# A change to a kernel

A Trainium2 kernel in Tile for eight cores. Each change is traced through the code before it is run; then its result is given, and at the end why.

## The inputs

From the reference program:

~~~python
D_MODEL = 1024
BATCH = 1
SEQ = 256
DEPTH = 1
DEC_BATCH = 1
DEC_SEQ = 512
PAST_LEN = 128
DIFF_HEADS = 4
DIFF_HEAD_DIM = 64
DIFF_WIDTH = DIFF_HEADS * 2 * DIFF_HEAD_DIM
NA_HEADS = 8
NA_HEAD_DIM = 64
NA_WIDTH = NA_HEADS * NA_HEAD_DIM
GRID_W = 64
NA_WIN_ROWS = 8
NA_WIN_COLS = 16
NA_QCB = NA_WIN_COLS
NA_KCB = 2 * NA_WIN_COLS
NA_NCB = GRID_W // NA_QCB
GATE_WIDTH = 2 * D_MODEL
IN_SPLITS = [DIFF_WIDTH, 2 * DIFF_WIDTH, 3 * DIFF_WIDTH, 3 * DIFF_WIDTH + NA_WIDTH, 3 * DIFF_WIDTH + 2 * NA_WIDTH, 3 * DIFF_WIDTH + 3 * NA_WIDTH]
IN_WIDTH = 3 * DIFF_WIDTH + 3 * NA_WIDTH + GATE_WIDTH
T5_BUCKETS = 32
T5_MAX_DIST = 128
Q_BLOCK = 128
N_EXPERTS = 16
EXPERT_FF = 2816
CAPACITY_FACTOR = 2
EPS = 1e-6
kernel_name = "hybrid_diffattn_natten_ec_encoder"
~~~

The reference program's inputs, by name, type and shape, before any split over the cores:

~~~text
x_prompt: bfloat16 [1, 256, 1024]
x_sample: bfloat16 [1, 512, 1024]
norm1_g: bfloat16 [1, 1024]
w_in: bfloat16 [1, 1024, 5120]
diff_q_norm: bfloat16 [1, 64]
diff_k_norm: bfloat16 [1, 64]
lambda_q1: bfloat16 [1, 64]
lambda_k1: bfloat16 [1, 64]
lambda_q2: bfloat16 [1, 64]
lambda_k2: bfloat16 [1, 64]
diff_subln_g: bfloat16 [1, 128]
rel_bias: bfloat16 [32, 4]
na_q_norm: bfloat16 [1, 64]
na_k_norm: bfloat16 [1, 64]
na_rpb: bfloat16 [1, 8, 15, 31]
w_branch_diff: bfloat16 [1, 512, 1024]
w_branch_na: bfloat16 [1, 512, 1024]
w_out: bfloat16 [1, 1024, 1024]
norm2_g: bfloat16 [1, 1024]
w_router: bfloat16 [1, 1024, 16]
w_expert_gate: bfloat16 [1, 16, 1024, 2816]
w_expert_up: bfloat16 [1, 16, 1024, 2816]
w_expert_down: bfloat16 [1, 16, 2816, 1024]
~~~

## The kernel

This version passes the check below. Parts that the changes do not touch are left out, as marked.

~~~python
import numpy as np
import ml_dtypes
import concourse.bass as bass
import concourse.tile as tile
from concourse import mybir
from concourse.libnrt import ArmIdentity
from concourse.replica_groups import get_dma_mask_from_physical
F32 = mybir.dt.float32
BF = mybir.dt.bfloat16
FH = mybir.dt.float16
I32 = mybir.dt.int32
ALU = mybir.AluOpType
ACTF = mybir.ActivationFunctionType
AX = mybir.AxisListType
PSUM = bass.MemoryType.PSUM
ALLG = [list(range(8))]
NEG = -1e30
EPS = 1e-6
NCELL = 37
CELL = 4096
DEPTH = 3
def input_shard_spec():
    al = ("core_a", "core_b", "hbm")
    return {
        "rel_bias": (None, ("core_a", "core_b")),
        "na_rpb": (None, al, None, None),
        "w_expert_gate": (None, al, None, None),
        "w_expert_up": (None, al, None, None),
        "w_expert_down": (None, al, None, None),
    }
def _t5_onehot():
    rel = np.arange(-511, 512)
    n = np.abs(rel)
    nf = np.maximum(n, 1).astype(np.float32)
    lg = np.log(nf / np.float32(8)) / np.float32(np.log(16.0)) * np.float32(8)
    large = np.minimum(8 + lg.astype(np.int32), 15)
    for e, b in ((8, 8), (16, 10), (32, 12), (64, 14)):
        large[n == e] = b
    bucket = np.where(rel > 0, 16, 0) + np.where(n < 8, n, large)
    oh = np.zeros((32, 1024), np.float32)
    oh[bucket, np.arange(1023)] = 1.0
    return oh
# ... lines 43 to 65 left out
def kernel(tc, ins, outs):
# ... lines 67 to 98 left out
    t5_d = nc.dram_tensor("t5_d", [1024], BF)
    na_d = nc.dram_tensor("na_d", [8, 63, 8], BF)
    na4_d = nc.dram_tensor("na4_d", [4, 127, 4], BF)
    from contextlib import ExitStack
    ctx = ExitStack()
    with ctx:
        ctx.enter_context(nc.allow_low_precision(reason="16-bit operands feed the PE"))
        ctx.enter_context(nc.allow_non_contiguous_dma(reason="small vectors and head slices"))
        X = ctx.enter_context(tc.tile_pool(name="mem", bufs=1, reuse_waits="tile"))
        PS = ctx.enter_context(tc.tile_pool(name="ps", bufs=1, space=PSUM))
        uid = [0]
        def T(shape, dt, name, off):
            uid[0] += 1
            return X.tile(shape, dt, name=f"{name}_{uid[0]}", offset=off)
        def nbytes(shape, dt):
            n = 4 if dt in (F32, I32) else 2
            for s in shape[1:]:
                n *= s
            return (n + 31) // 32 * 32
        class Bump:
            def __init__(self, start, end):
                self.o, self.end = start, end
            def __call__(self, shape, dt, name):
                t = T(shape, dt, name, self.take(nbytes(shape, dt)))
                return t
            def take(self, n):
                o = self.o
                self.o += (n + 31) // 32 * 32
                assert self.o <= self.end, (self.o, self.end)
                return o
        def pa(shape, dt=F32):
            return PS.tile(shape, dt, tag="pa", name="pa", bufs=3)
        def pb(shape, dt=F32):
            return PS.tile(shape, dt, tag="pb", name="pb", bufs=2)
        def pc(shape, dt=F32):
            return PS.tile(shape, dt, tag="pc", name="pc", bufs=3)
        S = [i * CELL for i in range(NCELL)]
        F = Bump(NCELL * CELL, 208 * 1024)
# ... lines 137 to 150 left out
        nhalf = F([128, 8], F32, "nhalf")
        lsum = F([128, 2], F32, "lsum")
        nlam = F([128, 1], F32, "nlam")
        wr = F([128, 8, 16], BF, "wr")
# ... lines 155 to 211 left out
        nc.scalar.dma_start(out=cst[:], in_=c_h[:, :])
        nc.gpsimd.dma_start(out=g1[:], in_=ins["norm1_g"][0].rearrange("(k p) -> p k", p=128))
        for t in (1, 2):
            for i in range(2):
                nc.sync.dma_start(out=xt3[t][:, i, :], in_=xsrc[t][:, :, i, :])
        nc.scalar.dma_start(out=rpb[:, 48:79], in_=ins["na_rpb"][0, 0])
        for h in range(2):
            for j in range(2):
                nc.sync.dma_start(out=wqk[:, :, h, j, :], in_=wj[:, :, 3 * h + j, bass.ds(pid * 64, 64)])
        nc.scalar.dma_start(out=naoh[:], in_=c_naoh[:, :])
        nc.scalar.dma_start(out=t5c[:], in_=ins["rel_bias"][:, :])
        nc.scalar.dma_start(out=t5oh[:], in_=oh_t5[:, :])
        for t in (0,):
# ... lines 225 to 231 left out
        for i, (a, b) in enumerate((("diff_q_norm", "na_q_norm"), ("diff_k_norm", "na_k_norm"))):
            nc.gpsimd.dma_start(out=gq[0:64, i : i + 1], in_=ins[a][0].unsqueeze(1))
            nc.gpsimd.dma_start(out=gq[64:128, i : i + 1], in_=ins[b][0].unsqueeze(1))
        for i, a in enumerate(("lambda_q1", "lambda_k1", "lambda_q2", "lambda_k2")):
            nc.gpsimd.dma_start(out=lamv[:, i, :], in_=ins[a][0:1, :].broadcast_to([128, 64]))
        m_ld = nc.sync.dma_start(out=mask[:], in_=c_mask[:, :].rearrange("p (t f) -> p t f", t=5))
        chain = []
        paced_last = []
        chain += [m_ld] * DEPTH
        def paced(out, in_):
            if paced_last:
                with tc.issue_after(paced_last[-1]):
                    d = nc.sync.dma_start(out=out, in_=in_)
            else:
                d = nc.sync.dma_start(out=out, in_=in_)
            paced_last.append(d.ins)
            if len(chain) >= DEPTH:
                tc.add_manual_dep(
                    d.ins, chain[-DEPTH].ins.name, mybir.DependencyInfo(mybir.DependencyClass.Sync, mybir.DependencyReason.DATA),
                    reason="pace",
                )
            chain.append(d)
        wgt = {}
        loads = []
        for e in range(2):
            for u in range(11):
                loads += [("gate", e, u), ("up", e, u)]
            loads += [("down", e, i) for i in range(12)]
        def load(idx):
            nm, e, i = loads[idx]
            cell = S[idx % NCELL]
            if nm == "down":
                q, f0 = i // 3, 8 * (i % 3)
                n = min(8, 22 - f0)
                t = T([128, n, 256], BF, "wd", cell)
                src = ins["w_expert_down"][0, e, f0 * 128 : (f0 + n) * 128, q * 256 : (q + 1) * 256].rearrange("(f p) c -> p f c", p=128)
            else:
                t = T([128, 8, 256], BF, "wg", cell)
                src = ins["w_expert_" + nm][0, e].rearrange("(k p) c -> p k c", p=128)[:, :, i * 256 : (i + 1) * 256]
            paced(t[:], src)
            wgt[nm, e, i] = t
        nc.vector.tensor_copy(out=idb[:], in_=idh)
# ... lines 274 to 283 left out
        st6 = sml([128, 2, 6, 3], BF, "st6")
        rxp = sml([128, 4], F32, "rxp")
        o_nm = [sml.take(32) for _ in range(4)]
        o_den = [sml.take(32) for _ in range(4)]
        def bias_rows():
            pn = pb([127, 80])
            nc.tensor.matmul(pn[:], lhsT=rpb[:], rhs=naoh[:], start=True, stop=True)
            nc.vector.tensor_copy(out=nar[:], in_=pn[:])
# ... lines 292 to 299 left out
            for h in range(2):
                pt = pb([1, 512])
                nc.tensor.matmul(pt[:], lhsT=t5c[:], rhs=t5oh[:, h * 512 : (h + 1) * 512], start=True, stop=True)
                nc.scalar.copy(out=t5row[:, h * 512 : (h + 1) * 512], in_=pt[:])
            nc.scalar.dma_start(out=t5_d[:].unsqueeze(0), in_=t5row[:])
        def transpose_x(t):
            pt = pc([128, 8, 128], BF)
            for k in range(8):
                nc.tensor.transpose(pt[:, k, :], x_tok[t][:, k * 128 : (k + 1) * 128], idb[:])
            if t in (3, 4, 0):
                nc.vector.tensor_copy(out=xT[:, :, t * 128 : (t + 1) * 128], in_=pt[:])
            else:
                nc.scalar.copy(out=xT[:, :, t * 128 : (t + 1) * 128], in_=pt[:])
        def warm(rhs, n, pool=None):
            lhs = idh if rhs.shape[0] == 128 else idh[0 : rhs.shape[0], 0:128]
            pw = (pool or pb)([128, 512])
            m = rhs.shape[1]
            for _ in range(n):
                nc.tensor.matmul(pw[:, 0:m], lhsT=lhs, rhs=rhs, start=True, stop=True)
# ... lines 319 to 334 left out
        for t in (2, 3, 4, 5):
            nc.scalar.activation(junk[:], x_tok[t], ACTF.Square, accum_out=ssx[:, t : t + 1])
        for t in (0, 1):
            nc.vector.scalar_tensor_tensor(
# ... lines 339 to 351 left out
        for w in range(2):
# ... lines 353 to 356 left out
            nc.vector.tensor_tensor(out=p3[:, :, 2], in0=r1, in1=p3[:, :, 1], op=ALU.subtract)
            pt = pc([3, 768], BF)
            for t in range(6):
                nc.tensor.transpose(pt[:, t * 128 : (t + 1) * 128], p3[:, t, :], idb[:])
            row = T([3, 768], BF, "row", o_SMr - 1568 if w else o_ye + 2048)
            nc.vector.tensor_copy(out=row[:], in_=pt[:])
            rowt.append(row)
        rowe, rowr = rowt
        HB = Bump(o_hR, o_hR + 16384)
        hq = [HB([128, 768], FH, "hq") for _ in range(2)]
        lq = [HB([128, 768], FH, "lq") for _ in range(2)]
        hk = HB([128, 768], FH, "hk")
        lk = HB([128, 768], FH, "lk")
        halves = (slice(0, 64), slice(64, 128))
        for t in (hq, lq):
            for h in range(2):
                nc.vector.memset(t[h][halves[1 - h], :], 0.0)
        vv = HB([128, 6, 256], FH, "vv")
        vo = HB([128, 3, 128], FH, "vo")
        nB = HB([128, 5, 256], BF, "nB")
        tB = T([128, 560], BF, "tB", o_ye)
        tBp = T([128, 288], BF, "tBp", o_ye + 1120)
        for t, sh in enumerate((0, -8, -16)):
            nc.gpsimd.dma_start(out=nB[:, t, :], in_=bass.AP(na_d, (sh + 16) * 8, [[8, 16], [504, 8], [1, 256]]))
        for t in range(2):
            nc.gpsimd.dma_start(out=nB[:, 3 + t, :], in_=bass.AP(na4_d, (32 - 32 * t) * 4, [[4, 32], [508, 4], [1, 256]]))
        nc.scalar.dma_start(out=tB[:], in_=bass.AP(t5_d, 0, [[1, 16], [64, 8], [1, 560]]))
        last_b = nc.scalar.dma_start(out=tBp[:], in_=bass.AP(t5_d, 256, [[1, 32], [64, 4], [1, 288]]))
        nc.gpsimd.tensor_tensor(out=nB[:], in0=nB[:], in1=mask[:], op=ALU.add)
        nc.sync.dma_start(out=xo[0:32, :], in_=x_p[0].rearrange("(r c) d -> c r d", c=64)[bass.ds(pid * 8, 8)])
        nc.sync.dma_start(out=xo[32:96, :], in_=x_s[0].rearrange("(r c) d -> c r d", c=64)[bass.ds(pid * 8, 8)])
        nc.sync.dma_start(out=g2b[:], in_=ins["norm2_g"][0:1, :].broadcast_to([96, 1024]))
        nc.gpsimd.dma_start(out=gsub[:], in_=ins["diff_subln_g"][0].unsqueeze(1))
        nc.gpsimd.dma_start(out=wr[:], in_=ins["w_router"][0].rearrange("(k p) e -> p k e", p=128))
        nc.gpsimd.dma_start(out=selt[:], in_=c_sel[bass.ds(pid, 1), :, :].rearrange("a p (t f) -> (a p) t f", t=4))
        nc.vector.tensor_copy(out=gqf[:], in_=gq[:])
        nc.vector.tensor_scalar(out=gqf[:, 0:1], in0=gqf[:, 0:1], scalar1=0.125, scalar2=None, op0=ALU.mult)
        nc.vector.tensor_scalar(out=gsf[:], in0=gsub[:], scalar1=0.8, scalar2=None, op0=ALU.mult)
        nc.gpsimd.tensor_tensor(out=lprod[:], in0=lamv[:, 0::2, :], in1=lamv[:, 1::2, :], op=ALU.mult)
        nc.vector.tensor_reduce(out=lsum[:], in_=lprod[:], axis=AX.X, op=ALU.add)
        for w, nm in ((wbd, "w_branch_diff"), (wbn, "w_branch_na")):
            wbv = ins[nm][0].rearrange("(k p) c -> p k c", p=128)
            for k in range(0, 4, 2):
                paced(w[:, k : k + 2, :], wbv[:, k : k + 2, :])
        wov = ins["w_out"][0].rearrange("(k p) c -> p k c", p=128)
        for k in range(0, 8, 2):
            paced(wo[:, k : k + 2, :], wov[:, k : k + 2, :])
        for i in range(17):
            load(i)
        for k in range(0, 8, 4):
            nc.gpsimd.tensor_tensor(
                out=whg[:, k : k + 4, :], in0=wraw[:, k : k + 4, 448:704],
                in1=g1f[:, 0, k : k + 4].unsqueeze(2).broadcast_to([128, 4, 256]), op=ALU.mult,
            )
        o_work = S[24]
        sq = T([128, 3, 512], F32, "sq", o_work)
        rs2_ = T([128, 2, 512], F32, "rs", o_work + 6144)
        qf2_ = T([128, 2, 512], F32, "qf", o_work + 10240)
        rs = [rs2_[:, 0, :], rs2_[:, 1, :], T([128, 512], F32, "rsp", o_work + 15360)[:]]
        qf = [qf2_[:, 0, :], qf2_[:, 1, :], T([128, 512], F32, "qfp", o_work + 17408)[:]]
        pq = [None] * 3
        pss = [None] * 3
        def project(dst, g, a, b):
            for i, (wt, k) in enumerate([(wt, k) for wt in (whi, wlo) for k in range(8)]):
                nc.tensor.matmul(
                    dst, lhsT=wt[:, k, g * 128 : (g + 1) * 128], rhs=xT[:, k, a:b], start=(i == 0), stop=(i == 15),
                )
        def sums(dst, src, a, b):
            nc.tensor.matmul(dst, lhsT=onesblk[:], rhs=src, start=True, stop=False)
            nc.tensor.matmul(dst, lhsT=one3[:], rhs=rowe[:, a:b], start=False, stop=True)
        def own_half(out, pv, r):
            nc.vector.scalar_tensor_tensor(
                out=out.rearrange("p (a c) -> p a c", a=2), in0=pv.unsqueeze(1).broadcast_to([128, 2, 64]), scalar=r,
                in1=corec[:, 1:3].unsqueeze(2).broadcast_to([128, 2, 64]), op0=ALU.mult, op1=ALU.mult,
            )
        def vproj(ti):
            pv = pc([128, 192])
            for k in range(8):
                nc.tensor.matmul(pv[:], lhsT=xT[:, k, ti * 128 : (ti + 1) * 128], rhs=whi[:, k, 256:448], start=(k == 0), stop=(k == 7))
            def ev():
                nc.scalar.activation(vv[:, ti, 0:128], pv[:, 0:128], ACTF.Copy, scale=rx[:, ti : ti + 1])
                own_half(vv[:, ti, 128:256], pv[:, 128:192], rx[:, ti : ti + 1])
            return ev
        def rms(i):
            nc.scalar.activation(rs[i], pss[i][:], ACTF.Ln)
            return nc.scalar.activation(rs[i], rs[i], ACTF.Exp, scale=-0.5)
        def scaled(i):
            for g in (i,) if i < 2 else range(2):
                c2 = slice(0, 512) if i < 2 else slice(g * 256, (g + 1) * 256)
                nc.vector.scalar_tensor_tensor(
                    out=qf[i][:, c2], in0=pq[i][:, c2], scalar=gqf[:, g : g + 1], in1=rs[i][:, c2], op0=ALU.mult, op1=ALU.mult
                )
        def split_q(h, cs, f):
            r = halves[h]
            fr, hr, lr = (a.rearrange("p (b t) -> p b t", t=128) for a in (f[r], hq[h][r, cs], lq[h][r, cs]))
            nc.scalar.copy(out=hr[:, :, ::-1], in_=fr)
            nc.vector.tensor_tensor(out=lr[:, :, ::-1], in0=fr, in1=hr[:, :, ::-1], op=ALU.subtract)
        def split_k(cs, f):
            nc.scalar.copy(out=hk[:, cs], in_=f)
            nc.vector.tensor_tensor(out=lk[:, cs], in0=f, in1=hk[:, cs], op=ALU.subtract)
        ET = mybir.EngineType
        with tc.manual_schedule(engines={ET.PE}):
            for g in range(2):
                pq[g] = pa([128, 512])
                project(pq[g][:], g, 256, 768)
                nc.scalar.activation(sq[:, g, :], pq[g][:], ACTF.Square)
            pq[2] = pa([128, 512])
            project(pq[2][:, 0:256], 0, 0, 256)
            pr1 = pb([128, 4])
            for i in range(3):
                t0 = 320 + 128 * i
                nc.tensor.matmul(pr1[:, i : i + 1], lhsT=rowr[:, t0 : t0 + 128], rhs=one3[:, 0:1], start=True, stop=True)
            nc.vector.tensor_copy(out=rxp[:, 0:3], in_=pr1[:, 0:3])
            rxb = T([128, 768], F32, "rxb", o_he1 + 2560)
            for a, b in ((0, 256), (256, 768)):
                pt = pc([128, 512])
                nc.tensor.matmul(pt[:, 0 : b - a], lhsT=one3[:], rhs=rowr[:, a:b], start=True, stop=True)
                nc.vector.tensor_copy(out=rxb[:, a:b], in_=pt[:, 0 : b - a])
            pss[0] = pc([128, 512])
            sums(pss[0][:], sq[:, 0, :], 256, 768)
            pss[1] = pc([128, 512])
            sums(pss[1][:], sq[:, 1, :], 256, 768)
            project(pq[2][:, 256:512], 1, 0, 256)
            rms(0)
            rms(1)
            nc.scalar.activation(sq[:, 2, :], pq[2][:], ACTF.Square)
            scaled(0)
            scaled(1)
            split_q(0, slice(256, 768), qf[0])
            split_k(slice(256, 768), qf[1])
            pss[2] = pc([128, 512])
            for g in range(2):
                sums(pss[2][:, g * 256 : (g + 1) * 256], sq[:, 2, g * 256 : (g + 1) * 256], 0, 256)
            o3 = rms(2)
            with tc.issue_after(o3.ins):
                nc.scalar.activation(lsum[:], lsum[:], ACTF.Exp)
            split_q(1, slice(256, 768), qf[0])
        def vodd(i):
            t0 = 320 + 128 * i
            pv = pc([128, 64])
            for k in range(8):
                nc.tensor.matmul(pv[:], lhsT=xT[:, k, t0 : t0 + 128], rhs=whi[:, k, 384:448], start=(k == 0), stop=(k == 7))
            return lambda: own_half(vo[:, i, :], pv[:], rxp[:, i : i + 1])
        gS = T([128, 8, 2, 96], FH, "gS", S[23])
        AB = Bump(o_work, S[29])
        o_pr = [AB.take(1024) for _ in range(4)]
        o_pTn = [AB.take(512) for _ in range(4)]
        pT_s = None
        o_pTs = AB.take(4096)
        o_pTp = AB.take(1024)
        pT_s = T([128, 4, 512], FH, "pTs", o_pTs)
        pT_p = T([128, 2, 256], FH, "pTp", o_pTp)
        gt0 = AB.take(4096)
        dl, nl = 0, 1
        units = []
        for i in range(4):
            units.append(dict(
                rows=dl, q=256 + 128 * i, k=(256, 768), dst=pT_s[:, :, i * 128 : (i + 1) * 128],
                bias=tB[:, 48 - 16 * i : 560 - 16 * i].rearrange("p (r c) -> p c r", r=8), pv="ds" if i == 3 else None,
            ))
        jobs = [(256 + 128 * j, 256 + 8 * k0, bi, k0) for j, (k0, bi) in enumerate(((0, 0), (8, 1), (24, 1), (32, 2)))]
        ns = []
        for q0, k0, bi, kk in jobs:
            if kk in (8, 24):
                vt = [vo[:, (kk - 8) // 16, :], vo[:, (kk - 8) // 16 + 1, :]]
            else:
                vt = [vv[:, 2 + kk // 16, 128:256], vv[:, 3 + kk // 16, 128:256]]
            ns.append(dict(rows=nl, q=q0, k=(k0, k0 + 256), bias=nB[:, bi, :], vt=vt, pv="n"))
        npr = []
        for i in range(2):
            npr.append(dict(rows=nl, q=128 * i, k=(0, 256), bias=nB[:, 3 + i, :], vt=[vv[:, 0, 128:256], vv[:, 1, 128:256]], pv="n"))
        dp = []
        for i in range(2):
            dp.append(dict(
                rows=dl, q=128 * i, k=(0, 256), dst=pT_p[:, :, i * 128 : (i + 1) * 128],
                bias=tBp[:, 32 - 32 * i : 288 - 32 * i].rearrange("p (r c) -> p c r", r=4), pv="dp" if i == 1 else None,
            ))
        units = [units[0], units[1], ns[0], units[2], ns[1], units[3], ns[2], dp[0], ns[3], dp[1], npr[0], npr[1]]
        def scores(u, i):
            n = u["k"][1] - u["k"][0]
            sc = pa([128, 512])
            r, ks, qs = u["rows"], slice(*u["k"]), slice(u["q"], u["q"] + 128)
            nc.tensor.matmul(sc[:, 0:n], lhsT=hq[r][:, qs], rhs=hk[:, ks], start=True, stop=False)
            nc.tensor.matmul(sc[:, 0:n], lhsT=lq[r][:, qs], rhs=hk[:, ks], start=False, stop=False)
            nc.tensor.matmul(sc[:, 0:n], lhsT=hq[r][:, qs], rhs=lk[:, ks], start=False, stop=True)
            u["sc"], u["n"] = sc, n
        def peak(u, i):
            n, sc = u["n"], u["sc"]
            nm = T([128, 1], F32, "nm", o_nm[i % 4])
            den = T([128, 1], F32, "den", o_den[i % 4])
            pr = T([128, 512], FH, "pr", o_pr[i % 4])
            b = u["bias"]
            sv = sc[:, 0:n] if len(b.shape) == 2 else sc[:, 0:n].rearrange("p (c r) -> p c r", r=b.shape[2])
            nc.vector.tensor_tensor_reduce(
                out=sv, in0=sv, in1=b, scale=-1.0, scalar=3e38, op0=ALU.add, op1=ALU.min, accum_out=nm[:]
            )
            u["pr"], u["den"], u["nm"] = pr, den, nm
        def expo(u, i):
            n, sc, pr, den, nm = u["n"], u["sc"], u["pr"], u["den"], u["nm"]
            nc.scalar.activation(pr[:, 0:n], sc[:, 0:n], ACTF.Exp, bias=nm[:], scale=-1.0, accum_out=den[:])
        def norm(u, i):
            n, pr, den = u["n"], u["pr"], u["den"]
            nc.vector.reciprocal(out=den[:], in_=den[:])
            nc.vector.tensor_scalar(out=pr[:, 0:n], in0=pr[:, 0:n], scalar1=den[:], scalar2=None, op0=ALU.mult)
        def transp(u, i):
            n, pr = u["n"], u["pr"]
            pt = pb([128, 4, 128], FH)
            for j in range(n // 128):
                nc.tensor.transpose(pt[:, j, :], pr[:, j * 128 : (j + 1) * 128], idh)
            u["pt"] = pt
        def copy_pt(u, i):
            n, pt = u["n"], u["pt"]
            if "dst" in u:
                dst = u["dst"]
            else:
                pTn = T([128, 2, 128], FH, "pTn", o_pTn[i % 4])
                dst = pTn[:]
            if i % 2:
                nc.vector.tensor_copy(out=dst, in_=pt[:, 0 : n // 128, ::-1])
            else:
                nc.scalar.copy(out=dst, in_=pt[:, 0 : n // 128, ::-1])
            u["pT"] = dst
        def attend(u, i):
            if u["pv"] == "n":
                py = pc([128, 128])
                for j in range(2):
                    nc.tensor.matmul(py[:], lhsT=u["vt"][j], rhs=u["pT"][:, j, :], start=(j == 0), stop=(j == 1))
                q0 = u["q"]
                if q0 < 256:
                    od, o = oS[:, q0 // 32 : q0 // 32 + 4, 1, 0:32], 4
                else:
                    od, o = oS[:, (q0 - 256) // 64 : (q0 - 256) // 64 + 2, 1, 32:96], 2
                u["ev"] = lambda: nc.vector.tensor_copy(out=od, in_=py[:].rearrange("p (o i) -> p o i", o=o))
            elif u["pv"] is not None:
                src, vt0, nt = (pT_s, 2, 4) if u["pv"] == "ds" else (pT_p, 0, 2)
                po = pc([128, 512])
                m = nt * 128
                for j in range(nt):
                    nc.tensor.matmul(po[:, 0:m], lhsT=vv[:, vt0 + j, 0:128], rhs=src[:, j, :], start=(j == 0), stop=(j == nt - 1))
                od = oS[:, :, 0, 0:32] if nt == 2 else oS[:, :, 0, 32:96]
                u["ev"] = lambda: nc.scalar.copy(out=od, in_=po[:, 0:m].rearrange("p (o t) -> p o t", o=8))
        def gate(g, a):
            pg = pc([128, 256])
            for k in range(8):
                nc.tensor.matmul(
                    pg[:], lhsT=whg[:, k, g * 128 : (g + 1) * 128], rhs=xT[:, k, a : a + 256], start=(k == 0), stop=(k == 7),
                )
            def ev():
                gt = T([128, 256], F32, "gt", gt0 + 1024 * (2 * g + a // 256 % 2))
                nc.vector.tensor_tensor(out=gt[:], in0=pg[:], in1=rxb[:, a : a + 256], op=ALU.mult)
                if a == 0:
                    dst, o = gS[:, :, g, 0:32], 8
                else:
                    dst, o = gS[:, a // 64 - 4 : a // 64, g, 32:96], 4
                return nc.scalar.activation(dst, gt[:].rearrange("p (o t) -> p o t", o=o), ACTF.Tanh, scale=0.5)
            return ev
        fill = {
            0: lambda: vproj(2), 1: lambda: vproj(3), 2: lambda: vproj(4), 3: lambda: vproj(5), 4: lambda: vodd(0),
            5: lambda: vodd(1), 6: lambda: vodd(2), 7: lambda: vproj(0), 8: lambda: vproj(1),
        }
        for i, (g, a) in enumerate(((0, 0), (1, 0), (0, 256), (1, 256), (0, 512), (1, 512))):
            fill[9 + i] = lambda g=g, a=a: gate(g, a)
        nu = len(units)
        fev = {}
        with tc.manual_schedule(engines={ET.PE, ET.DVE, ET.Activation}):
            for i in range(nu + 4):
                if i < nu:
                    scores(units[i], i)
                    peak(units[i], i)
                if 2 <= i < nu + 2:
                    transp(units[i - 2], i - 2)
                if i - 1 in fev:
                    last_t = fev.pop(i - 1)()
                if 1 <= i <= nu:
                    norm(units[i - 1], i - 1)
                if 2 <= i < nu + 2:
                    copy_pt(units[i - 2], i - 2)
                if 3 <= i < nu + 3 and "ev" in units[i - 3]:
                    units[i - 3]["ev"]()
                if i < nu:
                    expo(units[i], i)
                if i in fill:
                    fev[i] = fill[i]()
                if i == 2:
                    scaled(2)
                if i == 3:
                    for h in range(2):
                        split_q(h, slice(0, 256), qf[2][:, 0:256])
                    split_k(slice(0, 256), qf[2][:, 256:512])
                if i == 6:
                    nc.vector.tensor_scalar(
                        out=nlam[:], in0=lsum[:, 1:2], scalar1=lsum[:, 0:1], scalar2=-0.2, op0=ALU.subtract, op1=ALU.add
                    )
                if 2 <= i < nu + 2:
                    attend(units[i - 2], i - 2)
        with tc.issue_after(last_t.ins):
            nc.scalar.preload_act_table_set("natural_log_exp_and_others")
        load(17)
        def fl(t):
            return t[:].rearrange("p a b c -> p (a b c)") if len(t.shape) == 4 else t[:].rearrange("p a b -> p (a b)")
        A2A = dict(rearrange="R p (S f) -> S p (R f)", sizes={"f": 192})
        AG = dict(repeat="R p f -> S p R f")
        with tc.collective(replica_groups=ALLG, shared_outs=[fl(oR), fl(gR)], sems=2) as cc:
            s0, s1 = cc.sems
            i0 = cc.remote_dma_broadcast_einops(fl(oR), fl(oS), remote_sem=s0, **A2A)
            cc.wait_inc(s0, i0, acquire=[fl(oR)])
            i1 = cc.remote_dma_broadcast_einops(fl(gR), fl(gS), remote_sem=s1, **A2A)
            cc.wait_inc(s1, i1, acquire=[fl(gR)])
            chain += [cc.triggers[0]] * DEPTH
        load(18)
        chain += [last_t] * DEPTH
        for i in range(19, 27):
            load(i)
        M = Bump(o_he0, o_he0 + 4224 + 6144 + 1600 + 3072 + 4096)
        am = M([128, 4, 96], F32, "am")
        yN = M([128, 4, 96], FH, "yN")
        asq = M([128, 4, 96], BF, "asq")
        rsa = M([128, 4, 96], F32, "rsa")
        yD = M([128, 4, 96], FH, "yD")
        mT = M([128, 8, 96], FH, "mT")
        mt = [M([128, 4, 96], F32, "mt") for _ in range(4)]
        nc.vector.scalar_tensor_tensor(out=am[:], in0=oR[:, 1::2, 0, :], scalar=nlam[:], in1=oR[:, 0::2, 0, :], op0=ALU.mult, op1=ALU.add)
        nc.vector.tensor_tensor(out=asq[:], in0=am[:], in1=am[:], op=ALU.mult)
        nc.vector.tensor_tensor(out=yN[:], in0=oR[:, 0::2, 1, :], in1=oR[:, 1::2, 1, :], op=ALU.add)
        pss_ = pb([128, 384])
        nc.tensor.matmul(pss_[:], lhsT=onesbf[:], rhs=asq[:].rearrange("p a b -> p (a b)"), start=True, stop=True)
        rsaf = rsa[:].rearrange("p a b -> p (a b)")
        nc.scalar.activation(rsaf, pss_[:], ACTF.Ln, scale=1.0 / 128, bias=epst[:])
        nc.scalar.activation(rsaf, rsaf, ACTF.Exp, scale=-0.5)
        nc.vector.scalar_tensor_tensor(out=yD[:], in0=am[:], scalar=gsf[:], in1=rsa[:], op0=ALU.mult, op1=ALU.mult)
        bns, bds = [], []
        for h in range(2):
            bn = pa([128, 4, 96])
            bns.append(bn)
            for c in range(4):
                cc_ = slice((h * 4 + c) * 128, (h * 4 + c + 1) * 128)
                for k in range(4):
                    nc.tensor.matmul(bn[:, c, :], lhsT=wbn[:, k, cc_], rhs=yN[:, k, :], start=(k == 0), stop=(k == 3))
            nc.vector.scalar_tensor_tensor(
                out=mt[2 * h][:], in0=gR[:, 4 + 2 * h : 6 + 2 * h, :, :].rearrange("p a b c -> p (a b) c"), scalar=1.0, in1=bn[:],
# ... lines 697 to 699 left out
        for h in range(2):
            bd = pc([128, 4, 96])
            for c in range(4):
                cc_ = slice((h * 4 + c) * 128, (h * 4 + c + 1) * 128)
                for k in range(4):
                    nc.tensor.matmul(bd[:, c, :], lhsT=wbd[:, k, cc_], rhs=yD[:, k, :], start=(k == 0), stop=(k == 3))
# ... lines 706 to 716 left out
        warm(yD[:].rearrange("p a b -> p (a b)"), 7, pa)
        px = [pb([96, 512]), pb([96, 512])]
        for kh in range(2):
            for h in range(2):
                for k in range(4 * kh, 4 * kh + 4):
                    tp = nc.tensor.matmul(px[h][:], lhsT=mT[:, k, :], rhs=wo[:, k, h * 512 : (h + 1) * 512], start=(k == 0), stop=(k == 7))
        with tc.issue_after(tp.ins):
            warm(mT[:, 0:5, :].rearrange("p a b -> p (a b)"), 8, pa)
        for h in range(2):
            hc = slice(h * 512, (h + 1) * 512)
            nc.vector.scalar_tensor_tensor(out=x2[:, hc], in0=px[h][:], scalar=0.5, in1=xo[:, hc], op0=ALU.mult, op1=ALU.add)
            junk2 = T([96, 512], BF, "junk2", o_he0 + 1024 * h)
            nc.scalar.activation(junk2[:], x2[:, hc], ACTF.Square, scale=1.0 / 32, accum_out=ss2[:, h : h + 1])
        for h in range(2):
            hc = slice(h * 512, (h + 1) * 512)
            (nc.gpsimd, nc.vector)[h].tensor_tensor(out=xg[:, hc], in0=x2[:, hc], in1=g2b[:, hc], op=ALU.mult)
        nc.vector.tensor_scalar(out=ms2[:], in0=ss2[:, 0:1], scalar1=ss2[:, 1:2], scalar2=EPS, op0=ALU.add, op1=ALU.add)
        nc.gpsimd.tensor_tensor(out=rs2[:], in0=ms2[:], in1=nhalf[0:96, 0:1], op=ALU.pow)
        nc.vector.tensor_scalar(out=hS[:, 0:512], in0=xg[:, 0:512], scalar1=rs2[:], scalar2=None, op0=ALU.mult)
        nc.scalar.activation(hS[:, 512:1024], xg[:, 512:1024], ACTF.Copy, scale=rs2[:])
        hR = T([96, 2, 8, 512], FH, "hR", o_hR)
        hT = M([128, 8, 96], FH, "hT")
        for h in range(2):
            pt = pc([128, 4, 96], FH)
            for k in range(4):
                nc.tensor.transpose(pt[:, k, :], hS[:, (h * 4 + k) * 128 : (h * 4 + k + 1) * 128], idh[0:96, 0:96])
            if h == 0:
                nc.scalar.copy(out=hT[:, 0:4, :], in_=pt[:])
            else:
                nc.vector.tensor_copy(out=hT[:, 4:8, :], in_=pt[:])
        pl = pa([96, 16])
        for k in range(8):
            tl = nc.tensor.matmul(pl[:], lhsT=hT[:, k, :], rhs=wr[:, k, :], start=(k == 0), stop=(k == 7))
        with tc.issue_after(tl.ins):
            warm(hT[:, 0:5, :].rearrange("p a b -> p (a b)"), 4)
        nm = sm2([96, 1], F32, "nm2")
# ... lines 753 to 757 left out
        nc.vector.tensor_reduce(out=nm[:], in_=pl[:], axis=AX.X, op=ALU.max, negate=True)
        last_x = nc.scalar.activation(aff[:], pl[:], ACTF.Exp, bias=nm[:], accum_out=den[:])
        with tc.issue_after(last_x.ins):
            nc.scalar.activation(ss2[:, 0:1], nhalf[0:96, 0:1], ACTF.Silu)
        nc.vector.reciprocal(out=den[:], in_=den[:])
        nc.vector.tensor_scalar(out=aff[:], in0=aff[:], scalar1=den[:], scalar2=1e-30, op0=ALU.mult, op1=ALU.max)
# ... lines 764 to 772 left out
        tk = nc.tensor.transpose(pk[:], k3[:].rearrange("p a b -> p (a b)"), idb[0:96, 0:96])
        with tc.issue_after(tk.ins):
            warm(hT[:, 0:5, :].rearrange("p a b -> p (a b)"), 3)
        nc.vector.tensor_copy(out=kS[:], in_=pk[:])
        with tc.collective(replica_groups=ALLG, shared_outs=[hR[:], kR[:]], sems=3) as cc:
            s0, s1, s2 = cc.sems
            i0 = cc.remote_dma_broadcast_einops(hR[:, 0, :, :], hS[:, 0:512], remote_sem=s0, **AG)
# ... lines 780 to 792 left out
        with tc.manual_schedule(engines={ET.PE}):
            pkc = pb([96, 8, 2])
            for r in range(8):
                nc.tensor.matmul(pkc[:, r, :], lhsT=kR[:, r, :], rhs=selt[:, 0::2, 0], start=True, stop=True)
            rows = []
            for j in range(2):
# ... lines 799 to 801 left out
                nc.tensor.matmul(pr[:, 0:256], lhsT=selt[:, 2 * j, :], rhs=kR[:, :, 0:32], start=False, stop=True)
                rows.append(pr)
            sm3 = Bump(o_small, o_small + 1024)
            kc = sm3([96, 8, 2], F32, "kc")
# ... lines 806 to 809 left out
            OH = T([96, 8, 2, 96], FH, "OH", o_he1)
            GW = T([96, 8, 2, 96], BF, "GW", o_he1 + 3072)
            for r in range(8):
                for j in range(2):
# ... lines 814 to 820 left out
                    else:
                        ja = T([96, 512], BF, "ja", o_ye + 1024)
                        nc.scalar.activation(ja[:], rows[j][:], ACTF.Sign, bias=nkc[:, r, j : j + 1], accum_out=rank[:, r, j : j + 1])
                        io = iot2
                    (nc.gpsimd if r % 2 and j else nc.vector).tensor_scalar(out=OH[:, r, j, :], in0=io, scalar1=rank[:, r, j : j + 1], scalar2=None, op0=ALU.is_equal)
            xe = T([128, 8, 192], FH, "xe", o_gR)
            px6 = [pc([128, 2, 192]) for _ in range(3)] + [pb([128, 2, 192]) for _ in range(2)] + [pa([128, 2, 192])]
            def pick(k, r):
                nc.tensor.matmul(
                    px6[k % 6][:, k // 6, :], lhsT=hR[:, k // 4, r, (k % 4) * 128 : (k % 4 + 1) * 128],
                    rhs=OH[:, r, :, :].rearrange("p a b -> p (a b)"), start=(r == 0), stop=(r == 7),
                )
# ... lines 833 to 847 left out
        SM = T([96, 8, 2, 96], BF, "SM", o_oR)
        SMr = T([96, 8, 2, 96], BF, "SMr", o_SMr)
        def scatter_mats():
            for j in range(2):
                pt = pb([96, 8, 96], BF)
                for r in range(8):
                    nc.tensor.transpose(pt[:, r, :], GW[:, r, j, :], idb[0:96, 0:96])
                nc.vector.tensor_copy(out=SM[:, :, j, :], in_=pt[:])
            with tc.collective(replica_groups=ALLG, shared_outs=[fl(SMr)], sems=1) as cc:
                (rv,) = cc.sems
                inc = cc.remote_dma_broadcast_einops(fl(SMr), fl(SM), remote_sem=rv, **A2A)
                cc.wait_inc(rv, inc, acquire=[fl(SMr)])
# ... lines 860 to 867 left out
        for e in range(2):
            nsem = 0
            he = T([128, 22, 96], BF, "he", (o_he0, o_he1)[e])
            for u in range(11):
                pg = pa([128, 2, 2, 96])
                for f in range(2):
                    for w, nm_ in enumerate(("gate", "up")):
                        for k in range(8):
                            nc.tensor.matmul(
# ... lines 877 to 879 left out
                sl = T([128, 2, 96], F32, "sl", o_sl + 800 * (u % 2))
                nc.scalar.activation(sl[:], pg[:, 0, :, :], ACTF.Silu)
                nc.vector.tensor_tensor(out=he[:, 2 * u : 2 * u + 2, :], in0=sl[:], in1=pg[:, 1, :, :], op=ALU.mult)
                if e == 0 and u == 2:
                    scatter_mats()
            ye = T([96, 4, 256], BF, "ye", o_ye + 2048 * e)
            yT = {}
            def down(q):
                py = pb([128, 2, 96])
                for c in range(2):
                    for f in range(22):
                        nc.tensor.matmul(
                            py[:, c, :], lhsT=wgt["down", e, 3 * q + f // 8][:, f % 8, c * 128 : (c + 1) * 128], rhs=he[:, f, :],
                            start=(f == 0), stop=(f == 21),
                        )
                yT[q] = T([128, 2, 96], BF, "yT", o_yT + 384 * (q % 2))
                nc.vector.tensor_copy(out=yT[q][:], in_=py[:])
            def stream(q, mid):
                py = pb([96, 256])
                for f in range(22):
                    nc.tensor.matmul(
                        py[:], lhsT=he[:, f, :], rhs=wgt["down", e, 3 * q + f // 8][:, f % 8, :], start=(f == 0), stop=(f == 21),
                    )
                    if f == 7:
                        mid()
                nc.vector.tensor_copy(out=ye[:, q, :], in_=py[:])
            def turn(q):
                pt = pc([96, 256], BF)
                for c in range(2):
                    nc.tensor.transpose(pt[:, c * 128 : (c + 1) * 128], yT[q][:, c, :], idb[:])
                nc.scalar.copy(out=ye[:, q, :], in_=pt[:])
            def combine(q):
                acc = pc([96, 256])
                for r in range(8):
                    nc.tensor.matmul(acc[:], lhsT=SMr[:, r, e, :], rhs=yeR[e][:, q, r, :], start=(r == 0), stop=(r == 7))
                qs = slice(q * 256, (q + 1) * 256)
                nc.vector.tensor_tensor(out=x2[:, qs] if e == 0 else fS[:, q, :], in0=acc[:], in1=x2[:, qs], op=ALU.add)
            def send(dst, src, q):
                inc = cc.remote_dma_broadcast_einops(dst[:, q, :, :], src[:, q, :], remote_sem=cc.sems[nsem], **AG)
                cc.wait_inc(cc.sems[nsem], inc, acquire=[dst[:, q, :, :]])
            if e == 0:
                with tc.collective(replica_groups=ALLG, shared_outs=[yeR[e][:]], sems=4) as cc:
                    for q in range(4):
                        down(q)
# ... lines 924 to 929 left out
            else:
                with tc.collective(replica_groups=ALLG, shared_outs=[yeR[e][:], fR[:]], sems=8) as cc:
                    def run(*steps):
                        nonlocal nsem
                        with tc.manual_schedule(engines={ET.PE}):
                            for step in steps:
                                q = int(step[1])
                                if step[0] == "s":
                                    stream(q, lambda: run("t2"))
                                    send(yeR[e], ye, q)
                                    nsem += 1
# ... lines 941 to 950 left out
                    for arm in tc.SwitchCoreId([ET.Pool, ET.SP, ET.Activation], n=128):
# ... lines 952 to 964 left out
                        for q in range(4):
                            cc.wait_inc(cc.sems[4 + q], inc, acquire=[fR[:, q, 1:8, :]])
                            qs = slice(q * 256, (q + 1) * 256)
                            nc.sync.dma_start(out=o0[:, :, :, qs], in_=fR[0:32, q, :, :])
                            nc.scalar.dma_start(out=o1[:, :, :, qs], in_=fR[32:96, q, :, :])
# ... lines 970 to 973 left out
~~~

## The check

Each version is built for the chip and then run in the instruction-level simulator with its race detector on. The run must end, and the outputs must be finite and agree with the reference within bounds. A version can fail by a data race, a semaphore race, a deadlock, NaN or inf, wrong values, a read of memory that it has not written, or a refusal by the build. The simulator fills memory that was never written with NaN and refuses most reads of bytes that still belong to an earlier tile. Tile gives a tile its slot at its first write; tiles of one tag take their slots in the order in which the code first writes them, while other ready work may be reordered; a deadlock over slots is found when the kernel is built. The race detector takes semaphore waits and drains, with what follows from them, as order. Queue order serves between TensorE's matmuls and transposes, except in the row-tile case below; on another engine it does not order a compute instruction's write after an earlier compute instruction's read, whatever the distance. It also counts as data races, when nothing orders them, two engines on one PSUM bank and 32-partition quadrant, reads included; two matmuls from different row tiles of one tiling mode into one bank and quadrant; and two Pool instructions in which different Q7 cores both read or both write the same 16 partitions, the cores being counted from each operand's start partition. A wait on an engine's compute instruction covers its earlier compute instructions. Most reads of SBUF or PSUM bytes last written under another tensor's name are refused, padding included.

## Change 1, to the kernel above

~~~diff
--- before.py
+++ after.py
@@ -421,8 +421,9 @@
                 nc.tensor.matmul(
                     dst, lhsT=wt[:, k, g * 128 : (g + 1) * 128], rhs=xT[:, k, a:b], start=(i == 0), stop=(i == 15),
                 )
-        def sums(dst, src, a, b):
+        def sums(dst, src):
             nc.tensor.matmul(dst, lhsT=onesblk[:], rhs=src, start=True, stop=False)
+        def add_eps(dst, a, b):
             nc.tensor.matmul(dst, lhsT=one3[:], rhs=rowe[:, a:b], start=False, stop=True)
         def own_half(out, pv, r):
             nc.vector.scalar_tensor_tensor(
@@ -460,37 +461,42 @@
                 pq[g] = pa([128, 512])
                 project(pq[g][:], g, 256, 768)
                 nc.scalar.activation(sq[:, g, :], pq[g][:], ACTF.Square)
+            for g in range(2):
+                pss[g] = pb([128, 512])
+                sums(pss[g][:], sq[:, g, :])
+            for g in range(2):
+                add_eps(pss[g][:], 256, 768)
             pq[2] = pa([128, 512])
             project(pq[2][:, 0:256], 0, 0, 256)
-            pr1 = pb([128, 4])
+            pr1 = pc([128, 4])
             for i in range(3):
                 t0 = 320 + 128 * i
                 nc.tensor.matmul(pr1[:, i : i + 1], lhsT=rowr[:, t0 : t0 + 128], rhs=one3[:, 0:1], start=True, stop=True)
-            nc.vector.tensor_copy(out=rxp[:, 0:3], in_=pr1[:, 0:3])
+            project(pq[2][:, 256:512], 1, 0, 256)
             rxb = T([128, 768], F32, "rxb", o_he1 + 2560)
+            rxb_ps = []
             for a, b in ((0, 256), (256, 768)):
                 pt = pc([128, 512])
                 nc.tensor.matmul(pt[:, 0 : b - a], lhsT=one3[:], rhs=rowr[:, a:b], start=True, stop=True)
-                nc.vector.tensor_copy(out=rxb[:, a:b], in_=pt[:, 0 : b - a])
-            pss[0] = pc([128, 512])
-            sums(pss[0][:], sq[:, 0, :], 256, 768)
-            pss[1] = pc([128, 512])
-            sums(pss[1][:], sq[:, 1, :], 256, 768)
-            project(pq[2][:, 256:512], 1, 0, 256)
+                rxb_ps.append((a, b, pt))
             rms(0)
+            scaled(0)
             rms(1)
-            nc.scalar.activation(sq[:, 2, :], pq[2][:], ACTF.Square)
-            scaled(0)
             scaled(1)
+            nc.scalar.activation(lsum[:], lsum[:], ACTF.Exp)
             split_q(0, slice(256, 768), qf[0])
             split_k(slice(256, 768), qf[1])
+            split_q(1, slice(256, 768), qf[0])
+            nc.vector.tensor_copy(out=rxp[:, 0:3], in_=pr1[:, 0:3])
+            for a, b, pt in rxb_ps:
+                nc.vector.tensor_copy(out=rxb[:, a:b], in_=pt[:, 0 : b - a])
+            nc.scalar.activation(sq[:, 2, :], pq[2][:], ACTF.Square)
+        def prompt_sums():
             pss[2] = pc([128, 512])
             for g in range(2):
-                sums(pss[2][:, g * 256 : (g + 1) * 256], sq[:, 2, g * 256 : (g + 1) * 256], 0, 256)
-            o3 = rms(2)
-            with tc.issue_after(o3.ins):
-                nc.scalar.activation(lsum[:], lsum[:], ACTF.Exp)
-            split_q(1, slice(256, 768), qf[0])
+                sums(pss[2][:, g * 256 : (g + 1) * 256], sq[:, 2, g * 256 : (g + 1) * 256])
+                add_eps(pss[2][:, g * 256 : (g + 1) * 256], 0, 256)
+            return lambda: rms(2)
         def vodd(i):
             t0 = 320 + 128 * i
             pv = pc([128, 64])
@@ -611,15 +617,15 @@
                 return nc.scalar.activation(dst, gt[:].rearrange("p (o t) -> p o t", o=o), ACTF.Tanh, scale=0.5)
             return ev
         fill = {
-            0: lambda: vproj(2), 1: lambda: vproj(3), 2: lambda: vproj(4), 3: lambda: vproj(5), 4: lambda: vodd(0),
-            5: lambda: vodd(1), 6: lambda: vodd(2), 7: lambda: vproj(0), 8: lambda: vproj(1),
+            0: lambda: vproj(2), 1: lambda: vproj(3), 2: prompt_sums, 3: lambda: vodd(0), 4: lambda: vodd(1),
+            5: lambda: vproj(4), 6: lambda: vproj(5), 7: lambda: vodd(2), 8: lambda: vproj(0), 9: lambda: vproj(1),
         }
         for i, (g, a) in enumerate(((0, 0), (1, 0), (0, 256), (1, 256), (0, 512), (1, 512))):
-            fill[9 + i] = lambda g=g, a=a: gate(g, a)
+            fill[10 + i] = lambda g=g, a=a: gate(g, a)
         nu = len(units)
         fev = {}
         with tc.manual_schedule(engines={ET.PE, ET.DVE, ET.Activation}):
-            for i in range(nu + 4):
+            for i in range(nu + 5):
                 if i < nu:
                     scores(units[i], i)
                     peak(units[i], i)
@@ -631,15 +637,15 @@
                     norm(units[i - 1], i - 1)
                 if 2 <= i < nu + 2:
                     copy_pt(units[i - 2], i - 2)
-                if 3 <= i < nu + 3 and "ev" in units[i - 3]:
-                    units[i - 3]["ev"]()
+                if 4 <= i < nu + 4 and "ev" in units[i - 4]:
+                    units[i - 4]["ev"]()
                 if i < nu:
                     expo(units[i], i)
                 if i in fill:
                     fev[i] = fill[i]()
-                if i == 2:
+                if i == 4:
                     scaled(2)
-                if i == 3:
+                if i == 5:
                     for h in range(2):
                         split_q(h, slice(0, 256), qf[2][:, 0:256])
                     split_k(slice(0, 256), qf[2][:, 256:512])
@@ -647,8 +653,8 @@
                     nc.vector.tensor_scalar(
                         out=nlam[:], in0=lsum[:, 1:2], scalar1=lsum[:, 0:1], scalar2=-0.2, op0=ALU.subtract, op1=ALU.add
                     )
-                if 2 <= i < nu + 2:
-                    attend(units[i - 2], i - 2)
+                if 3 <= i < nu + 3:
+                    attend(units[i - 3], i - 3)
         with tc.issue_after(last_t.ins):
             nc.scalar.preload_act_table_set("natural_log_exp_and_others")
         load(17)
~~~

### Trace

1. Hunks in diff order.
   - `sums` loses its eps matmul, which becomes `add_eps` (one3, rowe).
   - First block: `pss[0]`/`pss[1]` move from tag pc to pb and come before `pq[2]`. `pr1` moves from pb to pc. The `rxp`/`rxb` copies move to the end. `scaled(0)` sits between `rms(0)` and `rms(1)`. The lsum Exp loses `issue_after`. `split_q(1, ...)` moves up. The Square of `pq[2]` is last.
   - `prompt_sums` (pss[2] in pc, reading `sq[:, 2, :]`) leaves the first block and becomes fill 2; `rms(2)` becomes its ev.
   - The fill table is renumbered, with gates at 10..15. The loop runs to `nu + 5`.
   - Unit ev goes to i-4, attend to i-3, `scaled(2)` to i=4, and the prompt splits to i=5.

2. `sums` with stop=False, then `add_eps` with start=True absent. pss[0] and pss[1] are open groups at the same time. Does one clear the other's bits? Each is `pb([128, 512])`, 2048 bytes, a bank of its own, so the zero regions differ. In pss[2] both groups share a bank, but g=0 is finished by `add_eps` before g=1 starts, and they use disjoint columns. The clear by g=1 leaves g=0's data in place, as the Trainium skill's PSUM page says of `first_mm` (bits, not data). Closed.

3. First-block slots, with PE in code order.
   - pa: pq[0], pq[1], pq[2] fill all three.
   - pb: pss[0], pss[1] fill both; the Ln in `rms` frees each.
   - pc: pr1 and the two `pt` fill three; the DVE copies after them free these, and no later PE instruction in this block needs pc.
   - The copies depend only on matmuls already issued. No cycle here.

4. pa in the loop, with `scaled(2)` (the last reader of pq[2]) moved from i=2 to i=4. Does scores(2) wait for pq[2]? Before the change `scaled(2)` already followed `peak(2)` on DVE, and `peak(2)` needs scores(2), so a fixed rotation would have hung the passing code. Slots must come from whichever is free. With two rotating: scores(0) after scaled(0), scores(1) after scaled(1), scores(2) after expo(0), scores(3) after expo(1), scores(4) after expo(2). Each expo comes earlier in ACT order. This count holds.

5. Overlays at `o_work = S[24]`, as byte offsets:
   - sq [128,3,512] F32: 0..6144, one tile; `sq[:, 2, :]` is 4096..6144.
   - rs2_: 6144..10240. qf2_: 10240..14336. rsp: 15360..17408. qfp: 17408..19456.
   - AB: o_pr 0..4096 (4 × 1024), o_pTn 4096..6144 (4 × 512), pTs 6144..10240, pTp 10240..11264, gt0 11264..15360.
   
   Thus `pr` of units 0..3 lies inside sq's bytes, and pTn as well.

6. Who still accesses sq when the loop begins? Before the change, the pss[2] `sums` ran inside the first block, so every access to sq preceded the loop. After it, `fill` has `2: prompt_sums`, and that PE matmul reads `src = sq[:, 2, g*256:...]` at i=2. sq's last accessor is therefore at i=2, in the PE order of the second block.

7. First write of `pr` for unit 0: `expo(units[0], 0)` at i=0, `nc.scalar.activation(pr[:, 0:n], ...)` with `T([128, 512], FH, "pr", o_pr[0])`, bytes 0..1024 of o_work. Those bytes belong to sq. Tile gives pr its place at this first write, which must follow the release of sq, and the release depends on all of sq's accessors. The wait is on the tile.

8. Trip by trip, with PE, DVE and ACT held in code order:
   - i=0: PE scores(0), vproj(2). DVE peak(0). ACT expo(0) waits for sq's release, hence for the two prompt_sums matmuls on sq.
   - i=1: PE scores(1), vproj(3). DVE peak(1), then norm(0), which waits for expo(0). ACT is held at expo(0).
   - i=2: PE scores(2) wants a pa slot; pq[2] holds one, and sc(0), sc(1) are freed only by expo(0), expo(1). So PE already stops at scores(2). Next would be `transp(units[0], 0)`, reading pr(0), again behind expo(0). Only after these in PE order does `fill[2]()` issue prompt_sums.
   
   The cycle: expo(0) → release of sq → prompt_sums on PE → scores(2) and transp(0) ahead of it on PE → expo(0). Nothing else can break it: `manual_schedule(engines={ET.PE, ET.DVE, ET.Activation})` forbids moving prompt_sums ahead of transp(0).

9. Might byte ranges rescue it? The rows read, 4096..6144, are overwritten in the loop only by pTn, first by unit 2's copy_pt at i=4, so the bytes themselves would be intact at i=2. But sq is one tile with one release. The code's own layout points the same way: rs[2] and qf[2], read in trips 2 to 5, are the separate tiles rsp and qfp, placed at 15360 and beyond, clear of AB. sq[:, 2] has no such tile. The finding stands.

10. Remaining places, briefly.
    - rs2_ and qf2_: last readers scaled(1) and the three splits on 256..768, all in the first block; pT_s is first written at i=2. No late reader.
    - rms(2) ev at i=3 precedes scaled(2) at i=4 and the splits at i=5; dp[0], index 7, is the first reader of columns 0..256.
    - vo: ns[1] (index 4) attends at i=7, with vo[0], vo[1] evacuated at 4 and 5; ns[2] (index 6) at 9, with vo[2] evacuated at 8. ds (index 5) at 8, with vv[5] evacuated at 7. dp[1] (index 9) at 12, with vv[1] evacuated at 10.
    - Tail: the gate at fill 15 is evacuated at i=16, inside `range(17)`; attend(11) at 14, its ev at 15. `last_t` is still a gate's Tanh.
    - pc: fill(i-1) and attend(i-1) are both evacuated in trip i, so three slots suffice.
    - The lsum Exp without `issue_after` still follows the tensor_reduce by data and precedes nlam at i=6.

11. Weighing. Partly left-out lines (_na_consts, bias_rows, run) do not bear on this. The one fault found is sq's late reader, moved behind the first write of pr over the same tile. The fixed PE order makes it certain on every schedule, and a slot cycle is found while the kernel is built. A refused stale read of sq would be the alternative only if the place were handed over before its last reader, which release by accessors does not do. The forecast is a deadlock.

Verdict before the run: it deadlocks (chance of passing: 7 in 100).

### Result

The version deadlocked.

~~~text
concourse.bass_interp.DeadlockException: Deadlock detected!
Tile pr_96_533 (needed by I-535, InstActivation from kernel.py::562) is waiting for a slot of tag 'offset=98304 bytes=1024 bufs=1 align_bytes=32' of pool 'mem' (bufs=1); live tiles on the bytes of that tag's free slots: sq_85_413.
Tile pa_567 (needed by I-568, InstMatmult from kernel.py::545) is waiting for a slot of tag 'pa' (without tag= or offset=, a tile's tag is its name) of pool 'ps' (bufs=3); all of that tag's slots are held by pa_462, pa_527, pa_545.
Tile wg_142_941 (needed by I-942, InstDMACopy from kernel.py::244) is waiting for a slot of tag 'offset=69632 bytes=4096 bufs=1 align_bytes=32' of pool 'mem' (bufs=1); live tiles on the bytes of that tag's free slots: whi_46_192.
If the tiles on a line above must be live at the same time, raise bufs= for their tag or give some of them another tag.
If tiles on the same bytes must be live at the same time, give one of them other bytes, for example with offset= or a larger ring window.
Core 0, ins I-553, InstActivation from kernel.py::438 deadlocked waiting for instruction I-535, InstActivation from kernel.py::562 to start in instruction I-553
Core 0, ins I-554, InstTensorScalarPtr from kernel.py::429 deadlocked waiting for instruction I-553, InstActivation from kernel.py::438 to complete in instruction I-554
Core 0, ins I-555, InstReciprocal from kernel.py::565 deadlocked waiting for instruction I-535, InstActivation from kernel.py::562 to complete in instruction I-555
Core 0, ins I-555, InstReciprocal from kernel.py::565 deadlocked waiting for instruction I-554, InstTensorScalarPtr from kernel.py::429 to start in instruction I-555
Core 0, ins I-556, InstTensorScalarPtr from kernel.py::566 deadlocked waiting for instruction I-555, InstReciprocal from kernel.py::565 to complete in instruction I-556
[cut]
~~~

## Trying a fix

Steps 6 to 8 found this fault. `pr_96_533` at 98304, which is `S[24]`, waits in I-535 for `sq_85_413`; `pa_567` is scores(2), stuck ahead of `prompt_sums`. The late reader needs bytes outside `sq`; `rs[2]` is idle until `rms(2)`. The message is cut.

~~~diff
--- before.py
+++ after.py
@@ -491,9 +491,9 @@
             for a, b, pt in rxb_ps:
                 nc.vector.tensor_copy(out=rxb[:, a:b], in_=pt[:, 0 : b - a])
-            nc.scalar.activation(sq[:, 2, :], pq[2][:], ACTF.Square)
+            nc.scalar.activation(rs[2], pq[2][:], ACTF.Square)
         def prompt_sums():
             pss[2] = pc([128, 512])
             for g in range(2):
-                sums(pss[2][:, g * 256 : (g + 1) * 256], sq[:, 2, g * 256 : (g + 1) * 256])
+                sums(pss[2][:, g * 256 : (g + 1) * 256], rs[2][:, g * 256 : (g + 1) * 256])
                 add_eps(pss[2][:, g * 256 : (g + 1) * 256], 0, 256)
             return lambda: rms(2)
~~~

`sq` now ends with the first block's sums, so expo(0) no longer waits for trip 2. The squares stay in `rsp`, clear of `AB`, until the Ln of `rms(2)`, which already depends on the matmuls that read them. Shape and dtype agree, and no bytes are added. The risk is a hidden second fault: `onesblk`, `one3` and `rowe` are also read later, and some placements are left out. The pa and pc counts hold, so passing is likely. Chance of passing: 82 in 100.

The patched version passed the check.

The run confirms that moving the prompt squares to `rs[2]` ends the deadlock, and the check then finds no second fault; the patched version was not run on a chip. The patch cures the fault and keeps the change. It occupies `rsp` from the Square on and leaves row 2 of `sq` unused, so `sq` could shrink to two rows. "Needs bytes outside `sq`" is too strong: here a tile released apart from `sq` is enough.

## Why change 1 failed

The rule, from the code and the message: a tile's bytes are freed as a whole, whichever rows remain to be read, and the release waits for every reader. In the passing kernel the pss[2] `sums` stood in the first block, ahead of the loop, so `sq` had no reader left when `expo(units[0], 0)` first wrote `pr`. The `wg_142_941` line is likely a consequence: 69632 is `S[17]`, `load(17)`, and `whi` still has stalled readers.

On a chip. The build stops while the instructions are being ordered, so no program exists and nothing reaches a chip.

The trace in hindsight. The trace's verdict was right. Steps 6 to 8 decided it, and the message answers step 9's question: sq was held whole.

Step 8, "DVE peak(1), then norm(0)", is incomplete: vproj(2)'s `ev` comes between them, and the message shows its `own_half` (I-554) waiting for the Copy (I-553) ahead of the reciprocal I-555. Step 9, "read in trips 2 to 5", is false for the failing version: `rms(2)` runs at i=3, `scaled(2)` at 4 and the splits at 5, so 3 to 5. Neither affects the cycle. In the patched version `rs[2]` is also read at i=2, by the `sums` of `prompt_sums`.

Step 10's re-timed accesses agree with the pass of the patched version.

To carry over. When a read of one slice of a tile is moved later, check which tiles on any bytes of the whole tile are first written before it: a tile is released whole, and the build deadlocks if the moved read is itself held behind such a write. Giving the late slice another tile clears the conflict if the read is not held behind the first write of a tile that must wait for that tile's release.
